# A change to a kernel

A Trainium2 kernel in Tile for eight cores. Each change is traced through the code before it is run; then its result is given, and at the end why.

## The inputs

From the reference program:

~~~python
D_MODEL = 1024
BATCH = 1
SEQ = 256
DEPTH = 2
CTX_LEN = 256
GRID_W = 64
N_MOD = 6
CONV_DIM = 512
CONV_K = 31
MLA_HEADS = 8
Q_LORA = 384
KV_LORA = 256
QK_NOPE = 64
QK_ROPE = 32
V_HEAD = 64
QK_HEAD = QK_NOPE + QK_ROPE
AXIS_PAIRS = QK_ROPE // 4
ROPE_THETA = 10000.0
SOFTMAX_SCALE = 1.0 / math.sqrt(QK_HEAD)
Q_BLOCK = 128
GMLP_DIM = 512
GMLP_GROUPS = 8
GMLP_GROUP_DIM = GMLP_DIM // GMLP_GROUPS
CHUNK = 128
N_BRANCH = 3
COL_Q = 2 * CONV_DIM
COL_KV = COL_Q + Q_LORA
COL_KR = COL_KV + KV_LORA
COL_GM = COL_KR + QK_ROPE
COL_GATE = COL_GM + 2 * GMLP_DIM
IN_DIM = COL_GATE + N_BRANCH * D_MODEL
D_FF = 2816
N_EXPERTS = 8
TOP_K = 2
D_FF_EXPERT = 3584
MOE_BLOCK = 128
N_DENSE_LAYERS = (DEPTH + 1) // 2
N_MOE_LAYERS = DEPTH // 2
RMS_EPS = 1e-6
LN_EPS = 1e-5
kernel_name = "hybrid_conv_mla_gmlp_moe_dit"
~~~

The reference program's inputs, by name, type and shape, before any split over the cores:

~~~text
x: bfloat16 [1, 256, 1024]
c: bfloat16 [1, 1024]
ctx: bfloat16 [1, 256, 1024]
c_ctx: bfloat16 [1024]
w_mod: bfloat16 [2, 1024, 6144]
b_mod: bfloat16 [2, 6144]
norm_g: bfloat16 [2, 4, 1024]
w_in: bfloat16 [2, 1024, 5792]
b_gate: bfloat16 [2, 3072]
conv_dw: bfloat16 [2, 31, 512]
conv_db: bfloat16 [2, 512]
conv_ln_g: bfloat16 [2, 512]
conv_ln_b: bfloat16 [2, 512]
w_conv_out: bfloat16 [2, 512, 1024]
q_norm_g: bfloat16 [2, 384]
w_uq: bfloat16 [2, 384, 768]
kv_norm_g: bfloat16 [2, 256]
w_ukv: bfloat16 [2, 256, 1024]
w_attn_out: bfloat16 [2, 512, 1024]
gmlp_ln_g: bfloat16 [2, 512]
gmlp_ln_b: bfloat16 [2, 512]
w_spatial: bfloat16 [2, 8, 128, 128]
b_spatial: bfloat16 [2, 8, 128]
w_gmlp_out: bfloat16 [2, 512, 1024]
w_out: bfloat16 [2, 1024, 1024]
ffn_w13: bfloat16 [1, 1024, 5632]
ffn_w2: bfloat16 [1, 2816, 1024]
router_w: bfloat16 [1, 1024, 8]
moe_w13: bfloat16 [1, 8, 1024, 7168]
moe_w2: bfloat16 [1, 8, 3584, 1024]
~~~

## The kernel

This version passes the check below. Parts that the changes do not touch are left out, as marked.

~~~python
import math
from contextlib import ExitStack
import numpy as np
import ml_dtypes
import concourse.bass as bass
from concourse import mybir
BF = mybir.dt.bfloat16
F32 = mybir.dt.float32
HF = mybir.dt.float16
AF = mybir.ActivationFunctionType
OP = mybir.AluOpType
AX = mybir.AxisListType
GROUPS = [list(range(8))]
ALL = ("core_a", "core_b", "hbm")
EPS_RMS = 1e-6
EPS_LN = 1e-5
SM_SCALE = 1.0 / math.sqrt(96.0)
def input_shard_spec():
    return {
        "x": (None, None, ALL),
        "ctx": (None, None, ALL),
        "norm_g": (None, None, ALL),
# ... lines 23 to 60 left out
def _slots():
    c = np.zeros((1, 264), np.float32)
    c[0, 0:256] = np.arange(256)
    c[0, 256:264] = np.arange(8)
    return c.astype(np.float16)
def _rope():
    t = np.arange(256)
    inv = (10000.0 ** (-np.arange(8, dtype=np.float32) / 8)).astype(np.float32)
    ang = np.stack([(t // 64).astype(np.float32)[:, None] * inv, (t % 64).astype(np.float32)[:, None] * inv])
    cs = np.zeros((128, 256), np.float32)
    for i in range(32):
        b, half, j = i // 16, (i % 16) // 8, i % 8
        cs[64 + i] = np.cos(ang[b, :, j])
        cs[96 + i] = np.sin(ang[b, :, j]) * (-1.0 if half == 0 else 1.0)
    return cs
class K:
    pass
def kernel(tc, ins, outs):
    nc = tc.nc
    V, S, G, T = nc.vector, nc.scalar, nc.gpsimd, nc.tensor
# ... lines 81 to 84 left out
    with tc.sbuf_pool(name="wp", bufs=1) as wp, tc.sbuf_pool(name="ap", bufs=1) as ap, \
# ... lines 86 to 89 left out
        def mm_tile():
            return pm.tile([128, 512], F32, name="mm", tag="mm")
        def sm_tile(shape=(128, 512), dt=F32):
            return psm.tile(list(shape), dt, name="smt", tag="smt")
        cst = wp.tile([128, 646], BF, name="cst")
        ident = cst[:, 0:128]
        nc.scalar.dma_start(out=cst[:], in_=consts_d[:, :])
        id16 = wp.tile([128, 128], HF, name="id16")
# ... lines 98 to 105 left out
        ET = mybir.EngineType
        crow = tp.tile([32, 128], BF, name="crow", tag="oT")
        nc.scalar.dma_start(out=crow[0:8, :], in_=ins["c"][0].rearrange("(k p) -> k p", p=128))
        nc.scalar.dma_start(out=crow[8:16, :], in_=ins["c_ctx"].rearrange("(k p) -> k p", p=128))
        x_sb = wp.tile([128, 4, 128], BF, name="x_sb")
# ... lines 111 to 113 left out
        L = [K(), K()]
        bulk = []
        def dep(inst, after):
            if after is not None:
                tc.add_manual_dep(inst.ins, after.ins.name, mybir.DependencyInfo(mybir.DependencyClass.Sync, mybir.DependencyReason.DATA), reason="pace")
        def big(out, in_, after=None, depth=4):
            d = nc.sync.dma_start(out=out, in_=in_)
            dep(d, after)
            if len(bulk) >= depth:
                dep(d, bulk[-depth])
            bulk.append(d)
            return d
        def load_mod(l, ms, after=None):
            k = L[l]
            if not hasattr(k, "wmod"):
                k.wmod = wq.tile([128, 8, 6, 128], BF, name="wmod", tag="wmod")
            src = ins["w_mod"][l].rearrange("(k p) (m n) -> p k m n", p=128, m=6)
            for m in ms:
                for q in range(2):
                    big(k.wmod[:, 4 * q:4 * q + 4, m, :], src[:, 4 * q:4 * q + 4, m, bass.ds(pid * 128, 128)], after)
        def load_small(l):
            k = L[l]
            v = wp.tile([48, 128], BF, name=f"vrow{l}")
# ... lines 137 to 149 left out
            k.gln = wp.tile([128, 2, 64], BF, name=f"gln{l}")
            q.dma_start(out=k.gln[:, 0, :], in_=ins["gmlp_ln_g"][l:l + 1, :].to_broadcast([128, 64]))
            q.dma_start(out=k.gln[:, 1, :], in_=ins["gmlp_ln_b"][l:l + 1, :].to_broadcast([128, 64]))
            k.bs = wp.tile([1, 128], BF, name=f"bs{l}")
            q.dma_start(out=k.bs[:], in_=ins["b_spatial"][l])
            k.ws = wp.tile([128, 128], BF, name=f"ws{l}")
            q.dma_start(out=k.ws[:], in_=ins["w_spatial"][l, 0])
        def cols_small(l):
            k = L[l]
            ps = psm.tile([128, 512], BF, name="smt", tag="smt")
            T.transpose(ps[:, 0:48], k.vrow[:], ident[0:48, 0:48])
            k.vc = wp.tile([128, 48], BF, name=f"vcol{l}")
            V.tensor_copy(k.vc[:], ps[:, 0:48])
            k.cvf = wp.tile([64, 3], F32, name=f"cvf{l}")
            V.tensor_copy(k.cvf[:], ps[0:64, 24:27])
            k.cvh = wp.tile([64, 2], F32, name=f"cvh{l}")
            V.tensor_scalar(k.cvh[:], ps[0:64, 25:27], 0.5, None, op0=OP.mult)
            V.tensor_scalar(k.vc[:, 0:16], ps[:, 0:16], 0.5, None, op0=OP.mult)
            k.gown = wp.tile([128, 1], F32, name=f"gown{l}")
            V.tensor_copy(k.gown[:], ps[:, 40:41])
            k.dwT, k.bmod, k.ng, k.bgate = k.vc[:, 0:16], k.vc[:, 27:33], k.vc[:, 33:37], k.vc[:, 37:40]
        def load_win(l, after=None, tiles=range(6)):
            k = L[l]
            if not hasattr(k, "win"):
                k.win = wq.tile([128, 8, 768], BF, name="win", tag="win")
                G.memset(k.win[:, :, 48:64], 0.0)
            src = ins["w_in"][l].rearrange("(k p) n -> p k n", p=128)
            w = k.win
            def ld(dst, off, n, dyn=True):
                big(w[:, :, dst:dst + n], src[:, :, bass.ds(pid * n + off, n)] if dyn else src[:, :, off:off + n], after)
            for t in tiles:
                if t == 0:
                    ld(0, 1024, 48)
                    ld(64, 1408, 32)
                    ld(96, 1664, 32, False)
                elif t == 1:
                    ld(128, 1696, 64)
                    ld(192, 2208, 64)
                elif t == 2:
                    ld(256, 0, 64)
                    ld(320, 512, 64)
                else:
                    for q in range(2):
                        big(w[:, 4 * q:4 * q + 4, 128 * t:128 * t + 128], src[:, 4 * q:4 * q + 4, bass.ds(pid * 128 + 2720 + 1024 * (t - 3), 128)], after)
        def load_mid(l, after=None):
            k = L[l]
            k.wuq = wp.tile([48, 8, 128], BF, name="wuq", tag="wuq")
            big(k.wuq[:, :, 0:96], ins["w_uq"][l].rearrange("(r p) n -> p r n", p=48), after)
            k.wukv = wp.tile([128, 8, 128], BF, name="wukv", tag="wukv")
            big(k.wukv[64:96], ins["w_ukv"][l].rearrange("(r p) n -> p r n", p=32), after)
            k.wcg = wp.tile([128, 8, 128], BF, name="wcg", tag="wcg")
            big(k.wcg[0:64], ins["w_conv_out"][l].rearrange("(r p) n -> p r n", p=64), after)
            big(k.wcg[64:128], ins["w_gmlp_out"][l].rearrange("(r p) n -> p r n", p=64), after)
            k.wao = wp.tile([64, 8, 128], BF, name="wao", tag="wao")
            big(k.wao[:], ins["w_attn_out"][l].rearrange("(r p) n -> p r n", p=64), after)
            k.wo = wp.tile([128, 8, 128], BF, name="wo", tag="wo")
            for q in range(2):
                big(k.wo[:, 4 * q:4 * q + 4], ins["w_out"][l].rearrange("(r p) n -> p r n", p=128)[:, 4 * q:4 * q + 4], after)
        def load_ffn(after=None):
            k = L[0]
            k.w13 = mo.tile([128, 8, 2, 352], BF, name="w13f", tag="mw13")
            src = ins["ffn_w13"][0].rearrange("(k p) (h n) -> p k h n", p=128, h=2)
            for h in range(2):
                for q in range(2):
                    big(k.w13[:, 4 * q:4 * q + 4, h, :], src[:, 4 * q:4 * q + 4, h, bass.ds(pid * 352, 352)], after)
            k.w2 = mo.tile([128, 3, 1024], BF, name="w2f", tag="mw2")
            big(k.w2[:, 0:2, :], ins["ffn_w2"][0, 0:256].rearrange("(t p) n -> p t n", p=128), after)
            big(k.w2[0:96, 2, :], ins["ffn_w2"][0, 256:352], after)
        moe_w13 = {}
        moe_w2 = {}
        w13src = ins["moe_w13"][0].rearrange("e (k p) (h n) -> e p k h n", p=128, h=2)
        def load_expert(e, after=None):
            t = mo.tile([128, 8, 2, 448], BF, name="mw13", tag="mw13")
            for h in range(2):
                for q in range(2):
                    big(t[:, 4 * q:4 * q + 4, h, :], w13src[e, :, 4 * q:4 * q + 4, h, bass.ds(pid * 448, 448)], after)
            moe_w13[e] = t
            t = mo.tile([128, 4, 1024], BF, name="mw2", tag="mw2")
            for q in range(2):
                big(t[0:112, 2 * q:2 * q + 2], ins["moe_w2"][0, e, 224 * q:224 * q + 224].rearrange("(t p) n -> p t n", p=112), after)
            moe_w2[e] = t
        def exchange(items, stream=None):
            with tc.collective(replica_groups=GROUPS, shared_outs=[o for o, _, _, _ in items], sems=len(items), stream=stream) as cc:
                incs = []
                for i, (o, s, kind, pat) in enumerate(items):
                    incs.append(cc.remote_dma_broadcast_einops(o, s, remote_sem=cc.sems[i], **{kind: pat}))
                for i, (o, s, kind, pat) in enumerate(items):
                    cc.wait_inc(cc.sems[i], incs[i], acquire=[o])
        csil = wp.tile([128, 8, 2], HF, name="csil")
        def mod_mm(l, ms):
            k = L[l]
            if not hasattr(k, "mod"):
                k.mod = wp.tile([128, 6, 2], F32, name=f"mod{l}")
            ps = sm_tile()
            for j, m in enumerate(ms):
                for kt in range(8):
                    T.matmul(ps[:, 2 * j:2 * j + 2], lhsT=k.wmod[:, kt, m, :], rhs=csil[:, kt, :], start=(kt == 0), stop=(kt == 7))
            m0, n = ms[0], len(ms)
            V.tensor_tensor(k.mod[:, m0:m0 + n, :], ps[:, 0:2 * n].rearrange("p (m s) -> p m s", s=2),
                            k.bmod[:, m0:m0 + n].unsqueeze(2).to_broadcast([128, n, 2]), OP.add)
        def sumsq_row(src, n, name, scale=1.0):
            sq = tp.tile([128, 512], BF, name="sq")
            S.activation(sq[:, 0:n], src, AF.Square, scale=scale)
            ps = sm_tile()
            T.matmul(ps[0:1, 0:n], lhsT=ones[:, 0:1], rhs=sq[:, 0:n], start=True, stop=True)
            row = tp.tile([1, 512], BF, name="ssrow")
            i = V.tensor_copy(row[:, 0:n], ps[0:1, 0:n])
            return row, i
        def ln_exp_table(after):
            dep(S.preload_act_table_set("natural_log_exp_and_others"), after)
        def rstd_bc(rows, n, dim, out, np_=128, lhs=None, k=8):
            ps = sm_tile()
            T.matmul(ps[0:np_, 0:n], lhsT=lhs if lhs is not None else ones[0:k, 0:np_], rhs=rows, start=True, stop=True)
            S.activation(out, ps[0:np_, 0:n], AF.Ln, bias=epsr[0:np_, :], scale=1.0 / dim)
            S.activation(out, out, AF.Exp, scale=-0.5)
        epsr = wp.tile([128, 1], F32, name="epsr")
        V.memset(epsr[:], EPS_RMS)
        epsl = wp.tile([128, 1], F32, name="epsl")
# ... lines 268 to 272 left out
        ptc = psm.tile([128, 512], BF, name="smt", tag="smt")
        T.transpose(ptc[:, 0:26], crow[0:26, :], ident[0:26, 0:26])
        vs0 = wp.tile([128, 10], BF, name="vs0")
# ... lines 276 to 278 left out
        h = wp.tile([128, 512], F32, name="h")
        pt = psm.tile([128, 512], BF, name="smt", tag="smt")
# ... lines 281 to 283 left out
        SEQS = ((0, 0, 256), (1, 256, 512))
        trig = []
        def pre_norm_send(l, which, n, name):
            k = L[l]
            A = wp.tile([128, 2], F32, name=f"A{l}{which}")
            msc = 1 if which == 0 else 4
            V.tensor_scalar(A[:], k.mod[:, msc, :], 1.0, None, op0=OP.add)
            V.tensor_tensor(A[:], A[:], k.ng[:, 2 * which:2 * which + 1].to_broadcast([128, 2]), OP.mult)
            hA = tp.tile([128, 512], HF, name="hA")
            for s, a, b in SEQS:
                if a < n:
                    V.tensor_scalar(hA[:, a:b], h[:, a:b], A[:, s:s + 1], None, op0=OP.mult)
            row, row_i = sumsq_row(h[:, 0:n], n, name)
            ln_exp_table(row_i)
            hall = ap.tile([128, 8, 512], HF, name="hall", tag="hall")
            rows = tp.tile([8, 512], BF, name="rows")
            exchange([(hall[:, :, 0:n], hA[:, 0:n], "repeat", "R p f -> S p R f"),
                      (rows[:, 0:n], row[:, 0:n], "repeat", "R s n -> S (R s) n")])
            rs = tp.tile([128, 512], F32, name="rs")
            rstd_bc(rows[:, 0:n], n, 1024, rs[:, 0:n])
            trig.append(row_i)
            return hall, rs
        def share_shift(specs, name):
            n = len(specs)
            src = wp.tile([128, n, 2], HF, name=f"shs{name}")
            for i, (l, m) in enumerate(specs):
                V.tensor_copy(src[:, i, :], L[l].mod[:, m, :])
            dst = wp.tile([128, 8, n * 2], HF, name=f"shd{name}")
            exchange([(dst[:], src[:].rearrange("p a b -> p (a b)"), "repeat", "R p f -> S p R f")], stream="sh")
            return dst
        def post_norm(l, ps, n, which):
            k = L[l]
            row, row_i = sumsq_row(ps[:, 0:n], n, "post", 0.5 if which == 0 else 1.0)
            ln_exp_table(row_i)
            rows = tp.tile([8, 512], BF, name="rows")
            exchange([(rows[:, 0:n], row[:, 0:n], "repeat", "R s n -> S (R s) n")])
            rs = tp.tile([128, 512], F32, name="rs")
            rstd_bc(rows[:, 0:n], n, 1024, rs[:, 0:n])
            Gt = wp.tile([128, 2], F32, name=f"G{l}{which}")
            V.tensor_tensor(Gt[:], k.mod[:, 2 if which == 0 else 5, :], k.ng[:, 2 * which + 1:2 * which + 2].to_broadcast([128, 2]), OP.mult)
            if which == 0:
                V.tensor_scalar(Gt[:], Gt[:], 0.5, None, op0=OP.mult)
            yn = tp.tile([128, 512], F32, name="yn", tag="tf", bufs=4)
            V.tensor_tensor(yn[:, 0:n], ps[:, 0:n], rs[:, 0:n], OP.mult)
            last = None
            for s, a, b in SEQS:
                if a < n:
                    last = V.scalar_tensor_tensor(h[:, a:b], yn[:, a:b], Gt[:, s:s + 1], h[:, a:b], OP.mult, OP.add)
            return last
        def prep(l):
            k = L[l]
            k.dg = wp.tile([128, 16, 64], BF, name="dg", tag="dg")
            (V if l == 0 else G).tensor_tensor(k.dg[:], I2.unsqueeze(1).to_broadcast([128, 16, 64]), k.dwT.unsqueeze(2).to_broadcast([128, 16, 64]), OP.mult)
            ps = psm.tile([128, 512], BF, name="smt", tag="smt")
            T.transpose(ps[:, 0:128], k.ws[:], ident)
            k.wsT = wp.tile([128, 128], BF, name=f"wsT{l}")
            V.tensor_copy(k.wsT[:], ps[:, 0:128])
        def swap_q(l):
            k = L[l]
            wv = k.wuq[:, :, 64:96].rearrange("p r (b h j) -> p r b h j", b=2, h=2)
            wsv = k.wuq[:, :, 96:128].rearrange("p r (b h j) -> p r b h j", b=2, h=2)
            for b in range(2):
                for hh in range(2):
                    G.tensor_copy(wsv[:, :, b, hh, :], wv[:, :, b, 1 - hh, :])
        def zbias(l, shd, idx, tiles, bias_name):
            ps = sm_tile()
            zb = wp.tile([128, len(tiles), 2], F32, name=bias_name)
            for j, (wf, M) in enumerate(tiles):
                for kt in range(8):
                    T.matmul(ps[0:M, 2 * j:2 * j + 2], lhsT=wf(kt), rhs=shd[:, kt, 2 * idx:2 * idx + 2], start=(kt == 0), stop=(kt == 7))
                V.tensor_copy(zb[0:M, j, :], ps[0:M, 2 * j:2 * j + 2])
            return zb
        def mixer(l, hall, rs, zb, nq, on_z, on_attn, on_wait):
# ... lines 357 to 360 left out
            def zmm(j, n):
                ps = mm_tile()
                for kt in range(8):
                    T.matmul(ps[:, 0:n], lhsT=k.win[:, kt, 128 * j:128 * j + 128], rhs=hall[:, kt, 0:n], start=(kt == 0), stop=(kt == 7))
                if l == 0:
                    pb = sm_tile()
                    for kt in range(8):
                        T.matmul(pb[:, 0:2], lhsT=k.win[:, kt, 128 * j:128 * j + 128], rhs=sh0[:, kt, 0:2], start=(kt == 0), stop=(kt == 7))
                    zt_ = wp.tile([128, 2], F32, name=f"zb0_{j}")
                    V.tensor_copy(zt_[:], pb[:, 0:2])
                    zbj[j] = zt_[:]
                return ps
            kT = tp.tile([96, 512], HF, name="kT")
            u_sb = tp.tile([64, 512], HF, name="u_sb")
            cvT = tp.tile([128, 512], HF, name="cvT")
            gates = tp.tile([128, 3, 512], HF, name="gates")
            gb = wp.tile([128, 3, 2], F32, name=f"gb{l}")
            def rope_to(dst, src_ps, n):
                t1 = tp.tile([128, 256], F32, name="rt1")
                t2 = tp.tile([128, 256], F32, name="rt2")
                V.tensor_tensor(t1[64:96], src_ps[64:96, 0:256], rope[64:96, :], OP.mult)
                V.tensor_tensor(t2[64:96], src_ps[96:128, 0:256], rope[96:128, :], OP.mult)
                V.tensor_tensor(dst[64:96, 0:256], t1[64:96], t2[64:96], OP.add)
                if n > 256:
                    S.copy(dst[64:96, 256:512], src_ps[64:96, 256:512])
            def gate_in(i):
                ps = zmm(3 + i, nq)
                V.tensor_tensor(gates[:, i, 0:nq], ps[:, 0:nq], rs[:, 0:nq], OP.mult)
                V.tensor_scalar(gb[:, i, :], zbj[3 + i], k.bgate[:, i:i + 1], 0.5, op0=OP.add, op1=OP.mult)
            ps = zmm(0, 512)
            zq = tp.tile([128, 512], F32, name="zq", tag="tf", bufs=4)
            zi = V.tensor_tensor(zq[:], ps[:], rs[:], OP.mult)
            cq = tp.tile([128, 512], HF, name="cq")
            sq = tp.tile([128, 512], BF, name="sq")
# ... lines 395 to 401 left out
            row2 = tp.tile([2, 512], HF, name="row2", tag="ssrow")
            V.tensor_scalar(row2[:], pr[0:2, :], 1.0 / 128, None, op0=OP.mult)
            cqa = ap.tile([128, 8, 512], HF, name="cqa", tag="xall")
            rows16 = tp.tile([16, 512], HF, name="rows16", tag="rows")
# ... lines 406 to 409 left out
            zc = tp.tile([128, 512], F32, name="zt", tag="tf", bufs=4)
            V.tensor_tensor(zc[:, 0:nq], p2[:, 0:nq], rs[:, 0:nq], OP.mult)
            hb2 = tp.tile([128, 2], F32, name="hb2")
            V.tensor_scalar(hb2[64:128], zbj[2][64:128, :], 0.5, None, op0=OP.mult)
            sg = tp.tile([64, 512], HF, name="sg")
            ust = tp.tile([128, 2, 272], HF, name="ust")
# ... lines 416 to 423 left out
            zt = tp.tile([128, 512], F32, name="zt", tag="tf", bufs=4)
# ... lines 425 to 438 left out
            sqc = tp.tile([128, 512], BF, name="sqc", tag="sq")
# ... lines 440 to 443 left out
            rkv = tp.tile([64, 512], F32, name="rkv", tag="tf", bufs=4)
# ... lines 445 to 449 left out
            rn = tp.tile([128, 4, 2], F32, name="rn")
# ... lines 451 to 462 left out
            st = tp.tile([128, 16], F32, name="st")
            V.tensor_copy(st[:, 0:ng], pst[:, 0:ng])
            sta = tp.tile([128, 8, 16], F32, name="sta")
            exchange([(sta[:, :, 0:ng], st[:, 0:ng], "repeat", "R p f -> S p R f")], stream="st")
            pn = psm.tile([128, 512], HF, name="smt", tag="smt")
            for t in range(nt):
                T.transpose(pn[:, t * 128:(t + 1) * 128], cvT[:, t * 128:(t + 1) * 128], id16[:])
            cvn = tp.tile([128, 512], HF, name="cvn")
# ... lines 471 to 479 left out
            rqs = tp.tile([128, 4], F32, name="rqs")
            V.tensor_scalar(rqs[:], rn[:, :, 0], SM_SCALE, None, op0=OP.mult)
            qT = tp.tile([96, 512], HF, name="qT")
# ... lines 483 to 490 left out
            vn = tp.tile([128, 4, 64], HF, name="vn")
            V.tensor_tensor(vn[:], pv[:, 0:256].rearrange("p (t c) -> p t c", c=64), rn[:, :, 1].unsqueeze(2).to_broadcast([128, 4, 64]), OP.mult)
            mv = tp.tile([128, 16], F32, name="mv")
# ... lines 494 to 496 left out
            var = tp.tile([128, 4, 2], F32, name="var")
# ... lines 498 to 501 left out
            nmr = tp.tile([128, 4, 1], F32, name="nmr")
            V.scalar_tensor_tensor(nmr[:, 0:nt], mvv[:, :, 0:1], -1.0, var[:, 0:nt, 0:1], OP.mult, OP.mult)
            cln = tp.tile([128, 512], HF, name="cln")
            pcv = psm.tile([128, 512], HF, name="smt", tag="smt")
# ... lines 506 to 513 left out
            vln = tp.tile([128, 4, 64], HF, name="vln")
# ... lines 515 to 520 left out
            hid = tp.tile([128, 512], HF, name="hid")
            hv = tp.tile([64, 512], HF, name="hv", tag="sg")
            S.activation(hid[0:64, 0:nq], pcv[0:64, 0:nq], AF.Tanh, bias=k.cvh[:, 1:2], scale=k.cvh[:, 0:1])
            def hid_out():
                V.tensor_scalar(hv[:, 0:nq], pcv[0:64, 0:nq], k.cvh[:, 0:1], k.cvh[:, 1:2], op0=OP.mult, op1=OP.add)
                V.tensor_tensor(hid[64:128, 0:nq], pg[0:64, 0:nq], u_sb[:, 0:nq], OP.mult)
                V.scalar_tensor_tensor(hid[0:64, 0:nq], hid[0:64, 0:nq], 1.0, hv[:, 0:nq], OP.add, OP.mult)
                hia = ap.tile([128, 8, 512], HF, name="hia", tag="hia")
                exchange([(hia[:, :, 0:nq], hid[:, 0:nq], "repeat", "R p f -> S p R f")])
                return hia
            po = mm_tile()
            def soft_a(i):
                s, a, t = units[i]
                nk = 512 if s == 0 else 256
                ti = a // 128 + t
                nm = tp.tile([128, 1], F32, name="nm", bufs=2)
                V.tensor_reduce(nm[:], scs[i][:, 0:nk], AX.X, OP.max, negate=True)
                nb = tp.tile([128, 1], F32, name="nb", bufs=2)
                V.tensor_tensor(nb[:], nm[:], rqs[:, ti:ti + 1], OP.mult)
                Pn[i] = tp.tile([128, 512], HF, name="P", bufs=2)
                sms[i] = tp.tile([128, 1], F32, name="ssum", bufs=2)
                S.activation(Pn[i][:, 0:nk], scs[i][:, 0:nk], AF.Exp, bias=nb[:], scale=rqs[:, ti:ti + 1], accum_out=sms[i][:])
            PTs = {}
            def soft_b(i):
                s, a, t = units[i]
                nk = 512 if s == 0 else 256
                if t == 0:
                    PTs[s] = tp.tile([128, 4, 256], HF, name="PT", bufs=2)
                V.reciprocal(sms[i][:], sms[i][:])
                dgn = tp.tile([128, 128], HF, name="dgn", bufs=2)
                V.tensor_scalar(dgn[:], id16[:], sms[i][:], None, op0=OP.mult)
                ppt = sm_tile()
                for kt in range(nk // 128):
                    T.matmul(ppt[:, kt * 128:(kt + 1) * 128], lhsT=Pn[i][:, kt * 128:(kt + 1) * 128], rhs=dgn[:], start=True, stop=True)
                V.tensor_copy(PTs[s][:, 0:nk // 128, t * 128:(t + 1) * 128], ppt[:, 0:nk].rearrange("p (k q) -> p k q", q=128))
            def pvmm(s, a, b):
                k0 = 0 if s == 0 else 256
                nkt = (512 - k0) // 128
                for kt in range(nkt):
                    T.matmul(po[0:64, a:b], lhsT=vn[:, k0 // 128 + kt, :], rhs=PTs[s][:, kt, :], start=(kt == 0), stop=(kt == nkt - 1))
# ... lines 561 to 570 left out
            oT = tp.tile([64, 512], HF, name="oT")
            V.tensor_copy(oT[:, 0:nq], po[0:64, 0:nq])
            oa = ap.tile([64, 8, 512], HF, name="oa", tag="xall")
# ... lines 574 to 585 left out
            y1 = tp.tile([128, 512], HF, name="y1")
            y2 = tp.tile([128, 512], HF, name="y2")
# ... lines 588 to 594 left out
            y3 = tp.tile([128, 512], HF, name="y2")
            V.scalar_tensor_tensor(y3[:, 0:nq], gates[:, 1, 0:nq], 1.0, pat[:, 0:nq], OP.add, OP.mult)
            V.tensor_tensor(y3[:, 0:nq], y3[:, 0:nq], y1[:, 0:nq], OP.add)
            ya = ap.tile([128, 8, 512], HF, name="ya", tag="hia")
# ... lines 599 to 602 left out
            return py
        def win_tiles(l):
            return [((lambda kt, j=j: L[l].win[:, kt, 128 * j:128 * j + 128]), 128) for j in range(6)]
        MAN = {ET.PE, ET.Activation, ET.DVE}
        mod_mm(0, [0, 1])
        sh0 = share_shift([(0, 0)], "a")
        hall, rs = pre_norm_send(0, 0, 512, "x0")
# ... lines 610 to 612 left out
        rope = wp.tile([128, 256], F32, name="rope")
# ... lines 614 to 618 left out
        prep(0)
        def attn0(i):
            mod_mm(0, [2, 3, 4, 5])
            cols_small(1)
            load_mod(1, [0, 1, 2, 3, 4, 5], i)
            load_win(1, i)
        def wait0():
            mod_mm(1, [0, 1, 2, 3, 4, 5])
        with tc.manual_schedule(engines=MAN):
            py = mixer(0, hall, rs, None, 512, lambda: None, attn0, wait0)
        sh1 = share_shift([(0, 3), (1, 0), (1, 3)], "b")
        post_norm(0, py, 512, 0)
        slc = wp.tile([128, 264], HF, name="slc")
        nc.scalar.dma_start(out=slc[:], in_=slots_d[0:1, :].to_broadcast([128, 264]))
        rw = wp.tile([128, 8], BF, name="rw")
        nc.scalar.dma_start(out=rw[:], in_=ins["router_w"][0])
        JT = [(0, 128), (128, 128), (256, 96)]
        ftiles = []
        for hh in range(2):
            for o, M in JT:
                ftiles.append(((lambda kt, hh=hh, o=o, M=M: L[0].w13[:, kt, hh, o:o + M]), M))
        zbf = zbias(0, sh1, 0, ftiles, "zbf")
        hall, rs = pre_norm_send(0, 1, 512, "f0")
        load_mid(1, trig[-1])
        prep(1)
        load_expert(0, trig[-1])
        Hs = tp.tile([128, 3, 512], HF, name="Hs", tag="gates")
        for j, (o, M) in enumerate(JT):
# ... lines 647 to 651 left out
            ta = tp.tile([128, 512], F32, name="zq", tag="tf", bufs=4)
            tg = tp.tile([128, 512], F32, name="zt", tag="tf", bufs=4)
            V.tensor_tensor(ta[0:M], pa[0:M, :], rs[0:M], OP.mult)
            V.tensor_tensor(tg[0:M], pgt[0:M, :], rs[0:M], OP.mult)
            sl = tp.tile([128, 512], HF, name="y1")
# ... lines 657 to 659 left out
        fsrc = ap.tile([128, 8, 512], HF, name="fsrc", tag="xall")
        for d in range(8):
            ps = mm_tile()
            for j, (o, M) in enumerate(JT):
                T.matmul(ps[:], lhsT=L[0].w2[0:M, j, d * 128:(d + 1) * 128], rhs=Hs[0:M, j, :], start=(j == 0), stop=(j == 2))
            if d % 2 == 0:
                S.copy(fsrc[:, d, :], ps[:])
            else:
                V.tensor_copy(fsrc[:, d, :], ps[:])
        def reduce_scatter(src, n):
            fr = ap.tile([128, 8, 512], HF, name="fr", tag="hia")
            exchange([(fr[:, :, 0:n], src[:, :, 0:n], "rearrange", "R p S f -> S p R f")])
            ps = mm_tile()
            for r in range(8):
                T.matmul(ps[:, 0:n], lhsT=id16[:], rhs=fr[:, r, 0:n], start=(r == 0), stop=(r == 7))
            return ps
        pf = reduce_scatter(fsrc, 512)
        post_norm(0, pf, 512, 1)
        zb1 = zbias(1, sh1, 1, win_tiles(1), "zb1")
        hall, rs = pre_norm_send(1, 0, 512, "x1")
        with tc.manual_schedule(engines=MAN):
            py = mixer(1, hall, rs, zb1, 256, lambda: load_expert(1, trig[-1]), lambda i: load_expert(2, i), lambda: None)
        post_norm(1, py, 256, 0)
        wq_cm.__exit__(None, None, None)
        mp = stack.enter_context(tc.sbuf_pool(name="mp", bufs=1))
        k = L[1]
        A = wp.tile([128, 1], F32, name="Af1")
        V.tensor_scalar(A[:], k.mod[:, 4, 0:1], 1.0, None, op0=OP.add)
        V.tensor_tensor(A[:], A[:], k.ng[:, 2:3], OP.mult)
        hA = tp.tile([128, 512], HF, name="hA")
        V.tensor_scalar(hA[:, 0:256], h[:, 0:256], A[:], None, op0=OP.mult)
        sq = tp.tile([128, 512], BF, name="sq")
        S.activation(sq[:, 0:256], h[:, 0:256], AF.Square)
        shr = wp.tile([128, 1], HF, name="shr")
# ... lines 694 to 699 left out
        rst = tp.tile([128, 26], F32, name="rst")
        rst_i = V.tensor_copy(rst[:], pst[:, 0:26])
        ln_exp_table(rst_i)
        rsa = tp.tile([128, 8, 26], F32, name="rsa", tag="sg")
        exchange([(rsa[:], rst[:], "repeat", "R p f -> S p R f")], stream="st")
        ptn = psm.tile([128, 512], HF, name="smt", tag="smt")
        for t in range(2):
            T.transpose(ptn[:, t * 128:(t + 1) * 128], hA[:, t * 128:(t + 1) * 128], id16[:])
        hns = tp.tile([128, 256], HF, name="hns", tag="cln")
        V.tensor_copy(hns[:], ptn[:, 0:256])
        hnf = ap.tile([128, 16, 256], HF, name="hnf", tag="hall")
        hn = hnf[:, 0:8, :]
        exchange([(hn, hns[:], "repeat", "R p f -> S p R f")])
        shf = wp.tile([128, 8], F32, name="shf")
        V.tensor_copy(shf[:], sh1[:, :, 4])
        iota = slc[:, 0:256]
        i8c = slc[:, 256:264]
        def b28(a):
            return a.unsqueeze(1).to_broadcast([128, 2, 8])
        def bl8(a):
            return a.unsqueeze(2).to_broadcast([128, 2, 8])
        red = wp.tile([128, 26], F32, name="red")
        V.tensor_reduce(red[:], rsa[:].rearrange("p r s -> p s r"), AX.X, OP.add)
        redt = red[:, 0:18].rearrange("p (t s) -> p t s", s=9)
        rsn = wp.tile([128, 2], F32, name="rsn")
        S.activation(rsn[:], redt[:, :, 8], AF.Ln, bias=epsr[:], scale=1.0 / 1024)
        S.activation(rsn[:], rsn[:], AF.Exp, scale=-0.5)
        lg = wp.tile([128, 2, 8], F32, name="lg")
        m8 = wp.tile([128, 2, 8], F32, name="m8")
        ix = wp.tile([128, 2, 8], mybir.dt.uint32, name="ix")
# ... lines 730 to 733 left out
        ixf = wp.tile([128, 2, 2], F32, name="ixf")
        V.tensor_copy(ixf[:], ix[:, :, 0:2])
        M1 = wp.tile([128, 2, 8], F32, name="M1")
        M2 = wp.tile([128, 2, 8], F32, name="M2")
        MM = wp.tile([128, 2, 8], BF, name="MM")
# ... lines 739 to 749 left out
        posm = wp.tile([128, 2, 8], F32, name="posm")
        V.scalar_tensor_tensor(posm[:], ppos, 1.0, MM[:], OP.add, OP.mult)
        V.tensor_scalar(posm[:], posm[:], -1.0, None, op0=OP.add)
        ci = wp.tile([1, 8], mybir.dt.int32, name="ci")
        cnt1 = wp.tile([1, 8], F32, name="cnt1")
        V.tensor_copy(cnt1[:], pp[0:1, 16:24])
        g1 = wp.tile([128, 2], F32, name="g1")
        g2 = wp.tile([128, 2], F32, name="g2")
# ... lines 758 to 762 left out
        gw = wp.tile([128, 2, 8], F32, name="gw")
# ... lines 764 to 766 left out
        hnat = wp.tile([128, 256], HF, name="hnat")
        gtb = wp.tile([128, 128], F32, name="gtb")
        def out_prep():
            hb = tp.tile([128, 256], HF, name="hb", tag="oT")
            V.tensor_copy(hb[:], h[:, 0:256])
            pout = psm.tile([128, 512], HF, name="smt", tag="smt")
            for t in range(2):
                T.transpose(pout[:, t * 128:(t + 1) * 128], hb[:, t * 128:(t + 1) * 128], id16[:])
            V.tensor_copy(hnat[:], pout[:, 0:256])
            Gt = wp.tile([128, 1], F32, name="Gtl")
            V.tensor_tensor(Gt[:], k.mod[:, 5, 0:1], k.ng[:, 3:4], OP.mult)
            dgt = wp.tile([128, 128], HF, name="dgt")
            V.tensor_scalar(dgt[:], id16[:], Gt[:], None, op0=OP.mult)
            pgb = sm_tile()
            T.matmul(pgb[:, 0:128], lhsT=ones, rhs=dgt[:], start=True, stop=True)
            V.tensor_copy(gtb[:], pgb[:, 0:128])
            V.tensor_copy(ci[:], cnt1[:])
        acc = [[mm_tile() for _ in range(2)] for _ in range(2)]
        def gather(e, b, Dp, xg):
            for t in range(2):
                V.tensor_scalar(Dp[:, t, :], iota[:, 128 * b:128 * b + 128], posm[:, t, e:e + 1], rsn[:, t:t + 1], op0=OP.is_equal, op1=OP.mult)
            for hf in range(2):
                px = sm_tile()
                for r in range(4):
                    for t in range(2):
                        T.matmul(px[:, r * 128:(r + 1) * 128], lhsT=hn[:, 4 * hf + r, t * 128:(t + 1) * 128], rhs=Dp[:, t, :], start=(t == 0), stop=(t == 1))
                V.tensor_tensor(xg[:, 4 * hf:4 * hf + 4, :], px[:].rearrange("p (k s) -> p k s", s=128),
                                shf[:, 4 * hf:4 * hf + 4].unsqueeze(2).to_broadcast([128, 4, 128]), OP.add)
        def spread(e, b, DG, ST, eng):
            for t in range(2):
                eng.tensor_scalar(DG[:, t, :], iota[:, 128 * b:128 * b + 128], posm[:, t, e:e + 1], gw[:, t, e:e + 1], op0=OP.is_equal, op1=OP.mult)
            pS = psm.tile([128, 512], HF, name="smt", tag="smt")
            for t in range(2):
                T.transpose(pS[:, t * 128:(t + 1) * 128], DG[:, t, :], id16[:])
            S.copy(ST[:], pS[:, 0:256])
        def up(e, xg, H):
            w13 = moe_w13[e]
            pa, pg = mm_tile(), mm_tile()
            for hh, p in ((0, pa), (1, pg)):
                for kt in range(8):
                    T.matmul(p[:, 0:448], lhsT=xg[:, kt, :], rhs=w13[:, kt, hh, :], start=(kt == 0), stop=(kt == 7))
            sl = mp.tile([128, 448], HF, name="sl2")
            S.activation(sl[:], pa[:, 0:448], AF.Silu)
            V.tensor_tensor(H[:], sl[:], pg[:, 0:448], OP.mult)
        def flip(H, HT):
            pT = psm.tile([128, 512], HF, name="smt", tag="smt")
            for j in range(4):
                T.transpose(pT[0:112, j * 128:(j + 1) * 128], H[:, j * 112:(j + 1) * 112], id16[:])
            V.tensor_copy(HT[0:112, :], pT[0:112, :])
        def down(e, HT, oe):
            w2 = moe_w2[e]
            for hf in range(2):
                po = mm_tile()
                for j in range(4):
                    T.matmul(po[:], lhsT=HT[0:112, j * 128:(j + 1) * 128], rhs=w2[0:112, j, hf * 512:(hf + 1) * 512], start=(j == 0), stop=(j == 3))
                if hf == 0:
                    S.copy(oe[:, 0:512], po[:])
                else:
                    V.tensor_copy(oe[:, 512:1024], po[:])
        def scatter(ST, oe, first, last):
            for t in range(2):
                for hf in range(2):
                    T.matmul(acc[t][hf][:], lhsT=ST[:, t * 128:(t + 1) * 128], rhs=oe[:, hf * 512:(hf + 1) * 512], start=first, stop=last, skip_group_check=True)
        def gather64(e, b, Dp, xg):
            for t in range(2):
                V.tensor_scalar(Dp[:, t, :], iota[:, 64 * b:64 * b + 64], posm[:, t, e:e + 1], rsn[:, t:t + 1], op0=OP.is_equal, op1=OP.mult)
            px = sm_tile()
            for r in range(8):
                for t in range(2):
                    T.matmul(px[:, r * 64:(r + 1) * 64], lhsT=hn[:, r, t * 128:(t + 1) * 128], rhs=Dp[:, t, :], start=(t == 0), stop=(t == 1))
            V.tensor_tensor(xg[:], px[:].rearrange("p (k s) -> p k s", s=64), shf[:].unsqueeze(2).to_broadcast([128, 8, 64]), OP.add)
        def spread64(e, b, DG, ST, eng):
            for t in range(2):
                eng.tensor_scalar(DG[:, t, :, :], iota[:, 64 * b:64 * b + 64].unsqueeze(1).to_broadcast([128, 2, 64]), posm[:, t, e:e + 1], gw[:, t, e:e + 1], op0=OP.is_equal, op1=OP.mult)
            pS = psm.tile([128, 512], HF, name="smt", tag="smt")
            for t in range(2):
                T.transpose(pS[:, t * 128:(t + 1) * 128], DG[:, t, :, :].rearrange("p a b -> p (a b)"), id16[:])
            S.copy(ST[:], pS[:, 0:256])
        def up64(e, xg, H):
            w13 = moe_w13[e]
            pag = mm_tile()
            for kt in range(8):
                for hh in range(2):
                    T.matmul(pag[64 * hh:64 * hh + 64, 0:448], lhsT=xg[:, kt, :], rhs=w13[:, kt, hh, :], start=(kt == 0), stop=(kt == 7), skip_group_check=True)
            sl = mp.tile([64, 448], HF, name="sl", bufs=2)
            S.activation(sl[:], pag[0:64, 0:448], AF.Silu)
            V.tensor_tensor(H[:], sl[:], pag[64:128, 0:448], OP.mult)
        def flip64(H, HT):
            pT = psm.tile([128, 512], HF, name="smt", tag="smt")
            for j in range(4):
                T.transpose(pT[0:112, j * 64:(j + 1) * 64], H[:, j * 112:(j + 1) * 112], id16[0:64, 0:64])
            V.tensor_copy(HT[0:112, :], pT[0:112, 0:256])
        def down64(e, HT, oe):
            w2 = moe_w2[e]
            po = mm_tile()
            for j in range(4):
                for hf in range(2):
                    T.matmul(po[64 * hf:64 * hf + 64, :], lhsT=HT[0:112, j * 64:(j + 1) * 64], rhs=w2[0:112, j, hf * 512:(hf + 1) * 512], start=(j == 0), stop=(j == 3), skip_group_check=True)
            S.copy(oe[:], po[:])
        def scatter64(ST, oe, first, last):
            for t in range(2):
                for hf in range(2):
                    T.matmul(acc[t][hf][:], lhsT=ST[64 * hf:64 * hf + 64, t * 128:(t + 1) * 128], rhs=oe[64 * hf:64 * hf + 64, :], start=first, stop=last, skip_group_check=True)
        xgs, Hs_, HTs, STs, oes = {}, {}, {}, {}, {}
        def do_gather(e):
            xgs[e] = mp.tile([128, 8, 64], HF, name="xg", bufs=2)
            gather64(e, 0, mp.tile([128, 2, 64], HF, name="Dp", bufs=2), xgs[e])
        def do_up(e):
            if e not in moe_w13:
                load_expert(e, rst_i)
            Hs_[e] = mp.tile([64, 448], HF, name="Hm", bufs=2)
            up64(e, xgs[e], Hs_[e])
        def do_flip(e):
            HTs[e] = mp.tile([128, 256], HF, name="HT", bufs=2)
            flip64(Hs_[e], HTs[e])
        def do_spread(e):
            STs[e] = mp.tile([128, 256], HF, name="ST", bufs=3)
            spread64(e, 0, mp.tile([128, 2, 2, 64], HF, name="DGp", bufs=2), STs[e], G)
        def do_down(e):
            oes[e] = mp.tile([128, 512], HF, name="oe", bufs=3)
            down64(e, HTs[e], oes[e])
        def overflow(e):
            with tc.If(cvals[e] > 64):
                xo = mp.tile([128, 8, 64], HF, name="xo")
                gather64(e, 1, mp.tile([128, 2, 64], HF, name="Do"), xo)
                Ho = mp.tile([64, 448], HF, name="Ho")
                up64(e, xo, Ho)
                So = mp.tile([128, 256], HF, name="So")
                spread64(e, 1, mp.tile([128, 2, 2, 64], HF, name="DGo"), So, V)
                HTo = mp.tile([128, 256], HF, name="HTo")
                flip64(Ho, HTo)
                oo = mp.tile([128, 512], HF, name="oo")
                down64(e, HTo, oo)
                scatter64(So, oo, False, False)
                with tc.If(cvals[e] > 128):
                    xo = tp.tile([128, 8, 128], HF, name="xo2", tag="PT", bufs=2)
                    gather(e, 1, tp.tile([128, 2, 128], HF, name="Do2", tag="qT"), xo)
                    Ho = tp.tile([128, 448], HF, name="Ho2", tag="u_sb")
                    up(e, xo, Ho)
                    So = tp.tile([128, 256], HF, name="So2", tag="oT")
                    spread(e, 1, tp.tile([128, 2, 128], HF, name="DGo2", tag="kT"), So, V)
                    HTo = tp.tile([128, 512], HF, name="HTo2", tag="cq")
                    flip(Ho, HTo)
                    oo = tp.tile([128, 1024], HF, name="oo2", tag="PT", bufs=2)
                    down(e, HTo, oo)
                    scatter(So, oo, False, False)
        with tc.manual_schedule(engines={ET.PE}):
            do_gather(0)
            for e in range(8):
# ... lines 916 to 919 left out
                if e == 0:
                    out_prep()
                    _, cvals = nc.values_load_multi_w_load_instructions(ci[0:1, 0:8], engines=[ET.PE, ET.Activation, ET.DVE], min_val=0, max_val=256)
                if e > 1:
                    scatter64(STs[e - 2], oes[e - 2], e == 2, False)
                if e > 0:
                    do_down(e - 1)
                do_flip(e)
                if e > 1:
                    overflow(e - 2)
            scatter64(STs[6], oes[6], False, False)
            overflow(6)
            do_down(7)
            overflow(7)
            scatter64(STs[7], oes[7], False, True)
        fs1 = ap.tile([128, 8, 2, 128], HF, name="fs1", tag="xall")
        for t in range(2):
            for hf in range(2):
                dst, src = fs1[:, 4 * hf:4 * hf + 4, t, :], acc[t][hf][:].rearrange("p (s d) -> p s d", d=128)
                if hf == 0:
                    S.copy(dst, src)
                else:
                    V.tensor_copy(dst, src)
        fr = ap.tile([128, 8, 256], HF, name="frm", tag="hia")
        exchange([(fr[:], fs1[:].rearrange("p s t d -> p s (t d)"), "rearrange", "R p S f -> S p R f")])
        py = mm_tile()
        for r in range(8):
            T.matmul(py[:, 0:256], lhsT=id16[:], rhs=fr[:, r, :], start=(r == 0), stop=(r == 7))
        ssn = wp.tile([128, 2], F32, name="ssn")
        sqj = tp.tile([128, 256], F32, name="sqj", tag="tf", bufs=4)
# ... lines 950 to 952 left out
        ssa = wp.tile([128, 8, 2], F32, name="ssa")
        exchange([(ssa[:], ssn[:], "repeat", "R p f -> S p R f")])
        yg = tp.tile([128, 2, 128], F32, name="yg", tag="tf", bufs=4)
        V.tensor_tensor(yg[:], py[:, 0:256].rearrange("p (t d) -> p t d", d=128), gtb[:].unsqueeze(1).to_broadcast([128, 2, 128]), OP.mult)
        rso = wp.tile([128, 2], F32, name="rso")
# ... lines 958 to 960 left out
        on = wp.tile([128, 2, 128], BF, name="on")
        for t in range(2):
            V.scalar_tensor_tensor(on[:, t, :], yg[:, t, :], rso[:, t:t + 1], hnat[:, t * 128:(t + 1) * 128], OP.mult, OP.add)
        oall = ap.tile([128, 2, 8, 128], BF, name="oall", tag="hall")
# ... lines 965 to 968 left out
~~~

## The check

Each version is built for the chip and then run in the instruction-level simulator with its race detector on. The run must end, and the outputs must be finite and agree with the reference within bounds. A version can fail by a data race, a semaphore race, a deadlock, NaN or inf, wrong values, a read of memory that it has not written, or a refusal by the build. The simulator fills memory that was never written with NaN and refuses most reads of bytes that still belong to an earlier tile. Tile gives a tile its slot at its first write; tiles of one tag take their slots in the order in which the code first writes them, while other ready work may be reordered; a deadlock over slots is found when the kernel is built.

## Change 1, to the kernel above

~~~diff
--- before.py
+++ after.py
@@ -311,12 +311,14 @@
             dst = wp.tile([128, 8, n * 2], HF, name=f"shd{name}")
             exchange([(dst[:], src[:].rearrange("p a b -> p (a b)"), "repeat", "R p f -> S p R f")], stream="sh")
             return dst
-        def post_norm(l, ps, n, which):
+        def post_norm(l, ps, n, which, hook=None):
             k = L[l]
             row, row_i = sumsq_row(ps[:, 0:n], n, "post", 0.5 if which == 0 else 1.0)
             ln_exp_table(row_i)
             rows = tp.tile([8, 512], BF, name="rows")
             exchange([(rows[:, 0:n], row[:, 0:n], "repeat", "R s n -> S (R s) n")])
+            if hook is not None:
+                hook()
             rs = tp.tile([128, 512], F32, name="rs")
             rstd_bc(rows[:, 0:n], n, 1024, rs[:, 0:n])
             Gt = wp.tile([128, 2], F32, name=f"G{l}{which}")
@@ -622,12 +624,15 @@
             cols_small(1)
             load_mod(1, [0, 1, 2, 3, 4, 5], i)
             load_win(1, i)
-        def wait0():
+        shl = []
+        def late_mod():
             mod_mm(1, [0, 1, 2, 3, 4, 5])
+            shl.append(share_shift([(1, 0), (1, 3)], "b"))
         with tc.manual_schedule(engines=MAN):
-            py = mixer(0, hall, rs, None, 512, lambda: None, attn0, wait0)
-        sh1 = share_shift([(0, 3), (1, 0), (1, 3)], "b")
-        post_norm(0, py, 512, 0)
+            py = mixer(0, hall, rs, None, 512, lambda: None, attn0, lambda: None)
+        sh1 = share_shift([(0, 3)], "c")
+        post_norm(0, py, 512, 0, late_mod)
+        shb = shl[0]
         slc = wp.tile([128, 264], HF, name="slc")
         nc.scalar.dma_start(out=slc[:], in_=slots_d[0:1, :].to_broadcast([128, 264]))
         rw = wp.tile([128, 8], BF, name="rw")
@@ -675,7 +680,7 @@
             return ps
         pf = reduce_scatter(fsrc, 512)
         post_norm(0, pf, 512, 1)
-        zb1 = zbias(1, sh1, 1, win_tiles(1), "zb1")
+        zb1 = zbias(1, shb, 0, win_tiles(1), "zb1")
         hall, rs = pre_norm_send(1, 0, 512, "x1")
         with tc.manual_schedule(engines=MAN):
             py = mixer(1, hall, rs, zb1, 256, lambda: load_expert(1, trig[-1]), lambda i: load_expert(2, i), lambda: None)
@@ -711,7 +716,7 @@
         hn = hnf[:, 0:8, :]
         exchange([(hn, hns[:], "repeat", "R p f -> S p R f")])
         shf = wp.tile([128, 8], F32, name="shf")
-        V.tensor_copy(shf[:], sh1[:, :, 4])
+        V.tensor_copy(shf[:], shb[:, :, 2])
         iota = slc[:, 0:256]
         i8c = slc[:, 256:264]
         def b28(a):
@@ -782,51 +787,6 @@
             V.tensor_copy(gtb[:], pgb[:, 0:128])
             V.tensor_copy(ci[:], cnt1[:])
         acc = [[mm_tile() for _ in range(2)] for _ in range(2)]
-        def gather(e, b, Dp, xg):
-            for t in range(2):
-                V.tensor_scalar(Dp[:, t, :], iota[:, 128 * b:128 * b + 128], posm[:, t, e:e + 1], rsn[:, t:t + 1], op0=OP.is_equal, op1=OP.mult)
-            for hf in range(2):
-                px = sm_tile()
-                for r in range(4):
-                    for t in range(2):
-                        T.matmul(px[:, r * 128:(r + 1) * 128], lhsT=hn[:, 4 * hf + r, t * 128:(t + 1) * 128], rhs=Dp[:, t, :], start=(t == 0), stop=(t == 1))
-                V.tensor_tensor(xg[:, 4 * hf:4 * hf + 4, :], px[:].rearrange("p (k s) -> p k s", s=128),
-                                shf[:, 4 * hf:4 * hf + 4].unsqueeze(2).to_broadcast([128, 4, 128]), OP.add)
-        def spread(e, b, DG, ST, eng):
-            for t in range(2):
-                eng.tensor_scalar(DG[:, t, :], iota[:, 128 * b:128 * b + 128], posm[:, t, e:e + 1], gw[:, t, e:e + 1], op0=OP.is_equal, op1=OP.mult)
-            pS = psm.tile([128, 512], HF, name="smt", tag="smt")
-            for t in range(2):
-                T.transpose(pS[:, t * 128:(t + 1) * 128], DG[:, t, :], id16[:])
-            S.copy(ST[:], pS[:, 0:256])
-        def up(e, xg, H):
-            w13 = moe_w13[e]
-            pa, pg = mm_tile(), mm_tile()
-            for hh, p in ((0, pa), (1, pg)):
-                for kt in range(8):
-                    T.matmul(p[:, 0:448], lhsT=xg[:, kt, :], rhs=w13[:, kt, hh, :], start=(kt == 0), stop=(kt == 7))
-            sl = mp.tile([128, 448], HF, name="sl2")
-            S.activation(sl[:], pa[:, 0:448], AF.Silu)
-            V.tensor_tensor(H[:], sl[:], pg[:, 0:448], OP.mult)
-        def flip(H, HT):
-            pT = psm.tile([128, 512], HF, name="smt", tag="smt")
-            for j in range(4):
-                T.transpose(pT[0:112, j * 128:(j + 1) * 128], H[:, j * 112:(j + 1) * 112], id16[:])
-            V.tensor_copy(HT[0:112, :], pT[0:112, :])
-        def down(e, HT, oe):
-            w2 = moe_w2[e]
-            for hf in range(2):
-                po = mm_tile()
-                for j in range(4):
-                    T.matmul(po[:], lhsT=HT[0:112, j * 128:(j + 1) * 128], rhs=w2[0:112, j, hf * 512:(hf + 1) * 512], start=(j == 0), stop=(j == 3))
-                if hf == 0:
-                    S.copy(oe[:, 0:512], po[:])
-                else:
-                    V.tensor_copy(oe[:, 512:1024], po[:])
-        def scatter(ST, oe, first, last):
-            for t in range(2):
-                for hf in range(2):
-                    T.matmul(acc[t][hf][:], lhsT=ST[:, t * 128:(t + 1) * 128], rhs=oe[:, hf * 512:(hf + 1) * 512], start=first, stop=last, skip_group_check=True)
         def gather64(e, b, Dp, xg):
             for t in range(2):
                 V.tensor_scalar(Dp[:, t, :], iota[:, 64 * b:64 * b + 64], posm[:, t, e:e + 1], rsn[:, t:t + 1], op0=OP.is_equal, op1=OP.mult)
@@ -885,31 +845,21 @@
         def do_down(e):
             oes[e] = mp.tile([128, 512], HF, name="oe", bufs=3)
             down64(e, HTs[e], oes[e])
-        def overflow(e):
-            with tc.If(cvals[e] > 64):
+        def overflow(e, b=1):
+            with tc.If(cvals[e] > 64 * b):
                 xo = mp.tile([128, 8, 64], HF, name="xo")
-                gather64(e, 1, mp.tile([128, 2, 64], HF, name="Do"), xo)
+                gather64(e, b, mp.tile([128, 2, 64], HF, name="Do"), xo)
                 Ho = mp.tile([64, 448], HF, name="Ho")
                 up64(e, xo, Ho)
                 So = mp.tile([128, 256], HF, name="So")
-                spread64(e, 1, mp.tile([128, 2, 2, 64], HF, name="DGo"), So, V)
+                spread64(e, b, mp.tile([128, 2, 2, 64], HF, name="DGo"), So, V)
                 HTo = mp.tile([128, 256], HF, name="HTo")
                 flip64(Ho, HTo)
                 oo = mp.tile([128, 512], HF, name="oo")
                 down64(e, HTo, oo)
                 scatter64(So, oo, False, False)
-                with tc.If(cvals[e] > 128):
-                    xo = tp.tile([128, 8, 128], HF, name="xo2", tag="PT", bufs=2)
-                    gather(e, 1, tp.tile([128, 2, 128], HF, name="Do2", tag="qT"), xo)
-                    Ho = tp.tile([128, 448], HF, name="Ho2", tag="u_sb")
-                    up(e, xo, Ho)
-                    So = tp.tile([128, 256], HF, name="So2", tag="oT")
-                    spread(e, 1, tp.tile([128, 2, 128], HF, name="DGo2", tag="kT"), So, V)
-                    HTo = tp.tile([128, 512], HF, name="HTo2", tag="cq")
-                    flip(Ho, HTo)
-                    oo = tp.tile([128, 1024], HF, name="oo2", tag="PT", bufs=2)
-                    down(e, HTo, oo)
-                    scatter(So, oo, False, False)
+                if b < 3:
+                    overflow(e, b + 1)
         with tc.manual_schedule(engines={ET.PE}):
             do_gather(0)
             for e in range(8):
@@ -920,16 +870,17 @@
                 if e == 0:
                     out_prep()
                     _, cvals = nc.values_load_multi_w_load_instructions(ci[0:1, 0:8], engines=[ET.PE, ET.Activation, ET.DVE], min_val=0, max_val=256)
-                if e > 1:
-                    scatter64(STs[e - 2], oes[e - 2], e == 2, False)
+                if e > 2:
+                    scatter64(STs[e - 2], oes[e - 2], False, False)
                 if e > 0:
                     do_down(e - 1)
                 do_flip(e)
-                if e > 1:
-                    overflow(e - 2)
+                if e == 1:
+                    scatter64(STs[0], oes[0], True, False)
+                if e > 0:
+                    overflow(e - 1)
+            do_down(7)
             scatter64(STs[6], oes[6], False, False)
-            overflow(6)
-            do_down(7)
             overflow(7)
             scatter64(STs[7], oes[7], False, True)
         fs1 = ap.tile([128, 8, 2, 128], HF, name="fs1", tag="xall")
~~~

### Trace

1. Hunks in order.
 - `post_norm` gains `hook=None`, called after the `rows` exchange and before `rs`.
 - `wait0` goes. `late_mod` runs `mod_mm(1, ...)` and `share_shift([(1, 0), (1, 3)], "b")` (tiles `shsb`, `shdb`). `sh1` now holds only `(0, 3)`, name "c".
 - `zb1` reads `shb` index 0 and `shf` reads `shb[:, :, 2]`.
 - `gather`, `spread`, `up`, `flip`, `down` and `scatter` are deleted, with mp tag `sl2`.
 - `overflow(e, b=1)` recurses with 64-row blocks to b=3, reusing mp tags `xo`, `Do`, `Ho`, `So`, `DGo`, `HTo`, `oo`.
 - The expert loop moves `scatter64(0)` to e=1, `overflow(e - 1)` to trip e, and `do_down(7)` ahead of scatter 6.

2. Column indices of the split share. `dst` is `[128, 8, n * 2]`, and spec i occupies columns 2i and 2i+1.
 - `sh1` has n=1. `zbias(0, sh1, 0, ftiles, ...)` reads `0:2`, which is (0,3) for both sequences and is in bounds.
 - `shb` has n=2: columns 0:2 are (1,0) and 2:4 are (1,3). `zbias(1, shb, 0, ...)` reads 0:2, formerly 2:4 of the three-spec tile. `shb[:, :, 2]` is (1,3) at s=0, formerly column 4.
 The values match under the new names. Printed uses of the old indices are all converted.

3. Are the operands of `late_mod` written in time? `mod_mm(1)` reads `k.wmod`, `csil` and `k.bmod`. `attn0` runs inside mixer 0 and calls `cols_small(1)`, which sets `k.bmod`, then `load_mod(1, [0..5], i)`, which fills all six m. If tag `wmod` has one slot, its former tile's last readers are `mod_mm(0, [2, 3, 4, 5])`, traced earlier in that same `attn0`. The new tile is read later than before, but wq leaves only at `wq_cm.__exit__`, after `post_norm(1, ...)`. No printed line makes another `wmod` tile. Nothing is read unwritten.

4. Does anything need `L[1].mod` between the old call and the new one? The printed readers are `share_shift` "b" (now after it), `pre_norm_send(1, ...)`, `post_norm(1, ...)` and the MoE lines. All follow `post_norm(0, py, 512, 0, late_mod)`. `post_norm(0)` itself uses `L[0].mod[:, 2]`, made in `attn0`. `shb = shl[0]` follows the call, so the list holds one entry. Closed.

5. PSUM in the hook. `sumsq_row` takes an smt tile, copied out to `row` before the exchange. `mod_mm` then takes one smt tile and frees it after a single `V.tensor_tensor`; `rstd_bc` takes the next. No two need to live together. `mod_mm` writes columns 0:12 in six groups, each completed by `stop=(kt == 7)` before the next `start`. By the Trainium skill's PSUM page a first matmul clears the bits and not the data, so finished columns survive. `py` is an mm tile with its own bank.

6. Could the added collective mix its increments with another's? Stream "sh" now carries a, c, b; the main stream carries the `rows` exchange between c and b. Each `exchange` opens its own `tc.collective` with `sems=len(items)`, waits on `cc.sems[i]` for its own `incs[i]` and acquires its own output. `shdc` and `shdb` are distinct wp names, so neither overwrites the other. All eight cores trace the same order, and b needs only `mod_mm(1)`, which needs weights and not b. No cycle appears, and no remote write lands on a shared tile.

7. The expert loop by hand.
 - e=0: `do_flip(0)`, no scatter.
 - e=1: down 0, flip 1, scatter 0 with first=True, overflow 0.
 - e=2: down 1, flip 2, overflow 1; no scatter.
 - e=3: scatter 1, down 2, flip 3, overflow 2.
 - e=7: scatter 5, down 6, flip 7, overflow 6.
 - Tail: down 7, scatter 6, overflow 7, scatter 7 with last=True.
 Scatters 0 to 7 and overflows 0 to 7 each occur once. The first write into the four `acc` tiles is scatter 0, with start set in all four, ahead of overflow 0. PE is under `manual_schedule(engines={ET.PE})`, and the TensorE page says matmuls complete in program order. Were an overflow ahead of it, its sum would be lost; here none is.

8. Slots. `ST` has 3: ST(4) at e=4 replaces ST(1), scattered at e=3; ST(7) replaces ST(4), scattered at e=6. `oe` has 3: oe(3) at e=4 replaces oe(0), scattered at e=1; oe(6) at e=7 replaces oe(3), scattered at e=5; oe(7) in the tail replaces oe(4), scattered at e=6. So `do_down(7)` before scatter 6 waits for nothing later. `HT` has 2: HT(7) replaces HT(5), read by down 5 at e=6. The calls for gather, up and spread in the loop are left out, but unchanged. Expert weights: overflow now follows its expert by one trip instead of two, so each `mw13` and `mw2` tile is held for less time. No wait points backward.

9. Do nested blocks deadlock on one-slot mp tags? Inner `xo` needs outer `xo` released; its last reader is outer `up64`, already issued. Likewise inner `So` and `oo` wait on outer `scatter64(So, oo, False, False)`, written before `if b < 3`. Can a tile be released from an outer If into an inner one? In the earlier code the outer block took three smt tiles and the inner four. With eight banks, six of them for mm tiles (`pm` has `bufs=6`, four held by `acc`), two remain for smt (`psm` has `bufs=2`), so the inner block necessarily took slots used in the outer one. The recursion asks for the same kind of reuse in SBUF. This closes on that count, with SBUF the less-evidenced part.

10. Values in the recursion. For b=2 `iota[:, 128:192]` and for b=3 `iota[:, 192:256]`; `iota` is 256 columns, so both are in bounds. Conditions are >64, >128, >192, and counts reach at most 256, so blocks cover 64..255 exactly once, as the old 64..127 and 128..255 did. `posm` is position or -1, and -1 matches no iota value. Both inner scatters keep first=False.

11. Engines and space. Inside the Ifs only PE, Activation and DVE work: `spread64(..., So, V)`, `S.activation`, `S.copy`, T. `cvals` is loaded for exactly these three, at e=0, before overflow 0 at e=1. The partition splits `pag[64:128]` and `ST[64:128]` are unchanged. Removing `sl2` frees 896 bytes per partition; `shs` and `shd` gain nothing in total (2 + 1 specs for 3) beyond padding. Printed code leaves no caller of the deleted helpers.

12. Weighing: indices, accumulation start, slot order and block coverage all close. The riskiest new access is the inner write of `xo` into the slot of the enclosing block's `xo`; it is closed by outer `up64` and `scatter64` preceding the recursive call, with slot reuse across nesting shown by the smt count. The second is the extra "sh" collective, closed by its own tiles and sems. The forecast is that the version passes.

Verdict before the run: it passes the check (chance of passing: 82 in 100).

### Result

The version passed the check.

## Why change 1 passed

A near version read memory that it had not written, or went out of bounds:

~~~text
concourse.bass_interp.WorkerFailure: Worker process crashed during simulation: 1 (exit code 1), 2 (exit code 1), 3 (exit code 1), 4 (exit code 1), 5 (exit code 1), 6 (exit code 1), 7 (exit code 1), 8 (exit code 1)
Worker 1 raised RuntimeError: Attempt to read data for psum tensor mm_1815 (id: 106) accessed memory that's potentially conflicting with
- mm_1696 (line 91, id: 100)
(The other workers' errors are in this exception's `raised`, and on stderr.)
~~~

From that version to this one:

~~~diff
--- before.py
+++ after.py
@@ -871,9 +871,11 @@
                     out_prep()
                     _, cvals = nc.values_load_multi_w_load_instructions(ci[0:1, 0:8], engines=[ET.PE, ET.Activation, ET.DVE], min_val=0, max_val=256)
-                if e > 1:
-                    scatter64(STs[e - 2], oes[e - 2], e == 2, False)
+                if e > 2:
+                    scatter64(STs[e - 2], oes[e - 2], False, False)
                 if e > 0:
                     do_down(e - 1)
                 do_flip(e)
+                if e == 1:
+                    scatter64(STs[0], oes[0], True, False)
                 if e > 0:
                     overflow(e - 1)
~~~

The easiest place to break is the first write into the four `acc` tiles. Trip e=1 now runs `overflow(e - 1)`, whose `scatter64(So, oo, False, False)` adds to all four when `cvals[0] > 64`. In the passing version `scatter64(STs[0], oes[0], True, False)`, under `if e == 1:`, is written just ahead of it. It starts each bank, PE follows the code's order through `manual_schedule(engines={ET.PE})`, and matmuls complete in program order. Every later scatter adds to a started sum.

The near version left scatter 0 to trip e=2 (`e == 2`), after overflow 0. There the conditional scatter, with start False, was the first write into `acc`, so it could add to what an earlier tile had left in the bank. The message fits: a read for `mm_1815` touched bytes "potentially conflicting with" `mm_1696`. The message does not say which tile `mm_1815` is, but the lines that differ move only scatter 0, which writes only the `acc` tiles. A later start=True would also have discarded the overflow's sum (not run to that point).

The deciding rule is the PSUM skill page's: unless the bits there are clear or the region was set to 0 first, the first matmul of a group must set the start flag, since one without it adds wherever the bit is set. The refusal of the stale read comes from the checker. In the kernel before change 1, scatter 0 at e=2 preceded `overflow(e - 2)` in the same trip, which protected this.

On a chip. No chip run of this version is shown, and a pass in the simulator leaves that open.

The trace in hindsight. The forecast was right. Step 7 decided it: scatter 0 at e=1 with start set, ahead of overflow 0, and eight scatters and eight overflows once each. Its remark about an overflow placed ahead named the lost sum, while the near run stopped earlier, on a read of another tile's bytes.

Step 6 is false in "waits on `cc.sems[i]`": `cc.wait_inc` only declares the count, and later accesses to the buffer in `acquire=[o]` wait for it. Its conclusion stands. Step 4 is false in "All follow": `share_shift` "b" runs inside that `post_norm` call, from the hook, though still after `mod_mm(1, ...)`.

Step 8 rested on left-out gather, up and spread calls, and step 9 carried a count of PSUM slots over to SBUF. The pass settles step 9's doubt about nested reuse of one-slot `mp` tags for the build; whether the simulator ran an inner block depends on expert counts that are not shown.

To carry over. When a conditional accumulating block moves earlier in a loop, check that the matmul with start set into the same PSUM tile still comes before it in the tensor queue's order.
